# Two transformer layers: differential attention, windowed pooling and gated feed-forward

A Trainium2 kernel in Tile, and a series of changes to it. Each change is traced through the code, then its result is given.

Weights stream in through `raw` tiles, and `split` or a like step turns each operand into a high and a low part, so that `product` and `in_turn` issue three matmuls per pair into one of eight `mm` PSUM banks. Many evictions, softmax steps and transposes are callbacks which `later` puts on a heap by a software `clock`; `run_due` runs them between matmul pairs, and `need` runs them early until given keys are ready. Most 128×128 transposes go through `turned`: 32×32 block transposes on VectorE, a store to DRAM and four strided loads back; part of the first attention block transposes on TensorE instead. Each tag has a fixed number of slots, and a tile returns its slot after its last accessor. Tile places the semaphores, and `tc.issue_after` adds chosen issue orders.

## The inputs

The reference program's inputs, by name, type and shape:

~~~text
x: float32 [1, 512, 1024]
norm1_g: float32 [2, 1024]
w_in: float32 [2, 1024, 6144]
q_norm_g: float32 [2, 128]
k_norm_g: float32 [2, 128]
lam_q1: float32 [2, 128]
lam_k1: float32 [2, 128]
lam_q2: float32 [2, 128]
lam_k2: float32 [2, 128]
subln_g: float32 [2, 256]
pool_w: float32 [2, 4, 256, 256]
pool_scale: float32 [2, 1024]
w_out: float32 [2, 1024, 1024]
norm2_g: float32 [2, 1024]
w_ffn_in: float32 [2, 1024, 5632]
w_ffn_out: float32 [2, 2816, 1024]
~~~

## The kernel

This version passes the check below. Parts that the changes do not touch are left out, as marked.

~~~python
import heapq
import math
from contextlib import ExitStack
import concourse.bass as bass
import concourse.tile as tile
from concourse import mybir
from concourse.masks import make_identity
from concourse._compat import with_exitstack
F32 = mybir.dt.float32
F32R = mybir.dt.float32r
BF16 = mybir.dt.bfloat16
AF = mybir.ActivationFunctionType
ALU = mybir.AluOpType
AX = mybir.AxisListType
PSUM = bass.MemoryType.PSUM
P = 128
D = 1024
S = 512
L = 2
NT = S // P
KD = D // P
QK = 128
VD = 256
CHUNK = 64
ROT = 32
HALF = ROT // 2
THETA = 500000.0
FF = 2816
EPS = 1e-6
WINDOWS = (2, 4, 8, 16)
MASKED = -3.0e38
RAWS, SPLITS = 7, 6
WARM = 8
GROUPS = (0, 4, 8, 12, 16)
PRODUCTS = (1, 4, 5, 6, 2, 7, 3)
LOADS = {1: (0, 0), 4: (1, 4), 5: (1, 0), 2: (0, 4)}
UNITS = {(0, 2): [(-1, 0)], (0, 7): [(-1, 1)], (0, 3): [(-1, 2)], (1, 1): [(-1, 3)],
         (1, 7): [(0, 0)], (1, 3): [(0, 1)], (2, 1): [(0, 2)], (2, 4): [(0, 3)],
         (2, 7): [(1, 0)], (2, 3): [(1, 1)], (3, 1): [(1, 2)], (3, 4): [(1, 3)],
         (3, 7): [(2, 0)], (3, 3): [(2, 1)], (4, 1): [(2, 2)], (4, 7): [(2, 3)]}
ODD = 20
HIDDEN_AT = {ODD: ("m",), 0: ("mj", "u"), 4: ("pr", "m"), 8: ("mj", "u"), 12: ("pr", "m"), 16: ("mj", "u")}
R_QG, R_LAM = 0, 256
ORDER = (3, 2, 1, 0)
SCORE_WAIT, PROB_WAIT, AV_WAIT, NORM_WAIT, MERGE_WAIT = 33600, 25200, 11400, 15000, 15000
QK_AWAY, SCORE_AWAY, PROB_AWAY, AV_AWAY, MERGE_AWAY = 28000, 26000, 32000, 18000, 24000
NORMED, ROTATED, JOINED, GATED, SUMMED, GATE = 7200, 2400, 2400, 4800, 9600, 2400
EARLY_BACK = 9600
HIDDEN_DELAYS = (26000, 28000), (8000, 14000)
def weight_plan():
    plan = []
    def block(name, layer, cols, k0=0, k1=KD):
        for k in range(k0, k1, 2):
            plan.append((name, layer, (k, k + 1), cols))
    def span(*parts):
        return [c for a, n in parts for c in range(a, a + n)]
    def qk(j):
        return span((1024 + 256 * j, 256), (2048 + 256 * j, 256))
    def vg(j):
        return span((3072 + 256 * j, 256), (5120 + 256 * j, 256))
    def ug(j):
        return span((256 * j, 256), (4096 + 256 * j, 256))
    def gate_up(f):
        return span((P * f, 256), (FF + P * f, 256))
    for layer in range(L):
        for i, j in enumerate(ORDER):
            block("w_in", layer, qk(j))
            if i >= 2:
                for cb in range(2):
                    k = 2 * ORDER[i - 2]
                    block("w_out", layer, span((512 * cb, 512)), k, k + 2)
            block("w_in", layer, vg(j))
            if i:
                block("w_in", layer, ug(ORDER[i - 1]))
        block("w_in", layer, ug(ORDER[3]))
        ks = [2 * j + a for j in ORDER[2:] for a in range(2)]
        for d in range(4):
            plan.append(("w_out", layer, ks, span((P * d, P), (P * (d + 4), P))))
        for k in range(4):
            plan.append(("w_ffn_in", layer, (k, k + 4), gate_up(ODD)))
        def out(f0, pairs):
            for i in pairs:
                plan.append(("w_ffn_out", layer, range(f0, f0 + 4), span((256 * i, 256))))
        def quarter(f0, side, k0, h):
            plan.append(("w_ffn_in", layer, (k0 + 2 * h, k0 + 2 * h + 1), gate_up(f0 + 2 * side)))
        for g, f0 in enumerate(GROUPS):
            for n in PRODUCTS:
                for h in range(2 if n in LOADS else 0):
                    quarter(f0, *LOADS[n], h)
                for source, i in UNITS.get((g, n), ()):
                    if source < 0:
                        if not i % 2:
                            block("w_ffn_out", layer, span((256 * i, 512)), ODD, ODD + 2)
                    else:
                        out(GROUPS[source], (i,))
        out(GROUPS[-2], range(4))
        out(GROUPS[-1], range(4))
    return plan
# ... lines 99 to 109 left out
):
    nc = tc.nc
    const = ctx.enter_context(tc.tile_pool(name="const", bufs=1))
    sb = ctx.enter_context(tc.tile_pool(name="sb", bufs=1))
    ps = ctx.enter_context(tc.tile_pool(name="ps", bufs=1, space=PSUM))
    hbm = ctx.enter_context(tc.tile_pool(name="hbm", bufs=1, space=bass.MemoryType.DRAM))
    def mm_ps():
        return ps.tile([P, 512], F32, name="mm", tag="mm", bufs=8)
    s_ps = tr_ps = mm_ps
    const.tile([P, 32], F32, name="pad")
    ident = const.tile([P, P], F32, name="ident")
    tab = const.tile([P, 2 * NT * ROT + 4 * 16], F32, name="tab")
    mhalf = const.tile([P, 4], F32, name="mhalf")
    scale = const.tile([P, 3 * L * KD + 4 * L], F32, name="scale")
    lam_tile = const.tile([P, 3 * L], F32, name="lam")
    neglam = [lam_tile[:, i:i + 1] for i in range(L)]
    l2s = [lam_tile[:, L + 2 * i:L + 2 * i + 2] for i in range(L)]
    cos_t = tab[:, :NT * ROT].rearrange("p (t r) -> p t r", t=NT)
    sin_t = tab[:, NT * ROT:2 * NT * ROT].rearrange("p (t r) -> p t r", t=NT)
    inv_t = tab[:, 2 * NT * ROT:].rearrange("p (j c) -> p j c", j=4)
    for tag, width, bufs in (("ss", 1, 4), ("r", 4, 4), ("ss4", 4, 4), ("st", 2, 4), ("mx", 2, 4), ("rc", 2, 4), ("sso", 1, 4),
                             ("head", 16, 2), ("stats", 24, 2)):
        sb.tile([P, width], F32, name=tag, tag=tag, bufs=bufs)
    sb.tile([P, 4, 4, ROT], F32, name="m12", tag="m12")
    halves = [sb.tile([P, 2, S], F32, name=f"res{i}", tag=f"res{i}") for i in range(KD // 2)]
    res = [halves[d // 2][:, d % 2, :] for d in range(KD)]
    lams = [sb.tile([P, 2, 2, QK], F32, name="lv", tag="up", bufs=2) for i in range(L)]
    sb.tile([P, 16 + S], F32, name="us", tag="us", bufs=2)
    def spread(row):
        return row.partition_broadcast(P)
    rotary, rms_rows = {}, {}
    def gain_column(layer, i):
        k = 3 * L * KD + 4 * layer + i
        return scale[:, k:k + 1]
    def head_gains(layer):
        g = sb.tile([P, 2, S], F32, name="hg", tag="hg")
        rms_rows[layer] = g[:, 1, :]
        cs, sn = rotary[layer] = [g[:, 0, i * VD:(i + 1) * VD].rearrange("p (a t r) -> p a t r", a=2, t=NT) for i in range(2)]
        row = sb.tile([P, 2, ROT], F32, name="gr", tag="m12")
        for a in range(2):
            nc.sync.dma_start(row[:, a, :], spread(rows[layer][R_QG + QK * a:R_QG + QK * a + ROT]))
        for a in range(2):
            def times(to, table, gains):
                nc.gpsimd.tensor_tensor(to, table, gains.unsqueeze(1).broadcast_to(list(table.shape)), op=ALU.mult)
# ... lines 154 to 159 left out
    def lambdas():
        for layer in range(L):
            lam_init = 0.8 - 0.6 * math.exp(-0.3 * layer)
            lv, nl = lams[layer], neglam[layer]
            lp = sb.tile([P, 2, QK], F32, name="lp", tag="qn", bufs=3)
            nc.vector.tensor_mul(lp, lv[:, :, 0, :], lv[:, :, 1, :])
            l2 = l2s[layer]
            nc.vector.tensor_reduce(l2, lp, axis=AX.X, op=ALU.add)
            nc.scalar.activation(l2, l2, AF.Exp)
            nc.vector.tensor_sub(nl, l2[:, 1:2], l2[:, 0:1])
            nc.vector.tensor_scalar_add(nl, nl, -lam_init)
    plan = weight_plan()
    at = [0]
    transfers = []
    def split(hi, lo, src):
        return nc.scalar.copy(hi, src), nc.vector.tensor_sub(lo, src, hi.bitcast(F32))
    def split_half(hi, lo, src):
        half = nc.scalar.activation(hi, src, AF.Copy, scale=0.5)
        return half, nc.vector.scalar_tensor_tensor(lo, src, 0.5, hi.bitcast(F32), op0=ALU.mult, op1=ALU.subtract)
    def loaded():
        i = at[0]
        at[0] += 1
        raw = sb.tile([P, 2, 512], F32, name="raw", tag="raw", bufs=RAWS)
        transfers.append(nc.sync.dma_start(raw.rearrange("p a b -> p (a b)"), wts[i]))
        return raw, i
    made = [None, None]
    def parts(raw, piece_no=None):
        hi = sb.tile([P, 2, 512], F32R, name="whi", tag="whi", bufs=SPLITS)
        lo = sb.tile([P, 2, 512], F32R, name="wlo", tag="wlo", bufs=SPLITS)
        if piece_no is None:
            made[:] = split(hi, lo, raw)
        else:
            nc.scalar.copy(hi, raw)
            made[0] = nc.scalar.activation(lo, raw, AF.Copy, scale=-1.0)
            nc.gpsimd.dma_start(lo.rearrange("p a b -> p (a b)"), wts[piece_no], accum_op=ALU.add)
        return hi, lo
    def rows_of(pair, n=2):
        hi, lo = (x.rearrange("p a b -> p (a b)").rearrange("p (k c) -> p k c", k=n) for x in pair)
        return [(hi[:, k, :], lo[:, k, :]) for k in range(n)]
    def piece(n=2, by_dma=False):
        raw, i = loaded()
        return rows_of(parts(raw, i if by_dma else None), n)
    def wblock(n):
        return [pair for _ in range(n // 2) for pair in piece()]
    clock = [0]
    waiting = []
    count = [0]
    running = [False]
    def later(delay, what):
        heapq.heappush(waiting, (clock[0] + delay, count[0], what))
        count[0] += 1
    def after(delay, what):
        if delay:
            later(delay, what)
        else:
            what()
    def run_due(done=None):
        if running[0]:
            return
        running[0] = True
        while waiting and (waiting[0][0] <= clock[0] if done is None else not done()):
            heapq.heappop(waiting)[2]()
        running[0] = False
        assert done is None or done()
    chain = [None]
    def chained():
        return tc.issue_after(chain[0].ins) if chain[0] is not None else ExitStack()
    def three(acc, a, b, start, stop):
        (ah, al), (bh, bl) = a, b
        check = dict(skip_group_check=True)
        nc.tensor.matmul(acc, lhsT=ah, rhs=bh, start=start, stop=False, **check)
        nc.tensor.matmul(acc, lhsT=ah, rhs=bl, start=False, stop=False, **check)
        last = nc.tensor.matmul(acc, lhsT=al, rhs=bh, start=False, stop=stop, **check)
        clock[0] += 3 * 512
        return last
    def in_turn(acc, pairs, start=True, stop=True):
        for i, (a, b) in enumerate(pairs):
            run_due()
            with chained() if not i else ExitStack():
                last = three(acc, a, b, start and not i, stop and i == len(pairs) - 1)
        chain[0] = last
    def product(acc, pairs):
        n = len(pairs)
        for i, ((ah, al), (bh, bl)) in enumerate(pairs):
            run_due()
            nc.tensor.matmul(acc, lhsT=ah, rhs=bh, start=i == 0, stop=False)
            nc.tensor.matmul(acc, lhsT=ah, rhs=bl, start=False, stop=False)
            last = nc.tensor.matmul(acc, lhsT=al, rhs=bh, start=False, stop=i == n - 1)
            clock[0] += 3 * acc.shape[-1]
        return last
    def transpose(dst, src):
        nc.tensor.transpose(dst, src, ident)
        clock[0] += 2 * P
    def turned(src, n, tag=None, bufs=1, near=None, wait=0, behind=True):
        if near is None:
            near = sb.tile([P, n * P], F32, name="near", tag=tag, bufs=bufs)
        away = hbm.tile([P, n * P], F32, name="away", tag="away", bufs=8)
        nc.vector.transpose(near.rearrange("p (c k j) -> p k c j", c=4, k=n), src.rearrange("p (k c i) -> p k c i", k=n, c=4))
        nc.sync.dma_start(away, near)
        def back():
            for c in range(4):
                nc.sync.dma_start(
                    near[32 * c:32 * (c + 1), :].rearrange("i (q r) -> i q r", q=4),
                    away.rearrange("(q i) (c r) -> c i q r", q=4, c=4)[c])
        def back_behind():
            with tc.issue_after(transfers[-1].ins):
                back()
        if wait:
            later(wait, back_behind if behind else back)
        else:
            back()
        return near.rearrange("p (q k j) -> p k q j", q=4, k=n)
    def squares_of(x):
        return x.rearrange("p k (q j) -> p k q j", q=4)
    def rsqrt_mean(ss, n, width, times=(1.0,), eps=None):
        r = sb.tile([P, width], F32, name="r", tag="r", bufs=4)
        part = width // len(times)
        for i, f in enumerate(times):
            cs = slice(i * part, (i + 1) * part)
            e = EPS / (f * f) if eps is None else eps[i]
            nc.vector.tensor_scalar(r[:, cs], ss[:, cs], 1.0 / (n * f * f), e, op0=ALU.mult, op1=ALU.add)
        nc.gpsimd.tensor_tensor(r, r, mhalf[:, :width], op=ALU.pow)
        return r
    def small(name, width=1):
        return sb.tile([P, width], F32, name=name, tag=name, bufs=4)
    ready = set()
    def need(*keys):
        run_due(lambda: all(k in ready for k in keys))
    def gain(i, k):
        return scale[:, L * KD + i * KD + k:L * KD + i * KD + k + 1]
    def new_xT():
        xh = sb.tile([P, KD, S], F32R, name="xh", tag="xh")
        xl = sb.tile([P, KD, S], F32R, name="xl", tag="xl")
        return xh, xl
    def pair(name, tag, n):
        return [sb.tile([P, n, S], F32R, name=name + part, tag=tag, bufs=2) for part in "hl"]
    def rotate(qn, t, layer):
        cs, sn = rotary[layer]
        both = sb.tile([P, 4, 4, ROT], F32, name="m12", tag="m12")
        def by(to, x, table):
            to, x = (v.rearrange("p (a h) r -> p a h r", a=2) for v in (to, x))
            nc.vector.tensor_mul(to, x, table.unsqueeze(2).broadcast_to(list(x.shape)))
        m1, m2 = both[:, 0], both[:, 1]
        by(m1, qn[:, :, :ROT], cs[:, :, t, :])
        for a in range(2):
            b = (1 - a) * HALF
            here = slice(a * HALF, (a + 1) * HALF)
            by(m2[:, :, here], qn[:, :, b:b + HALF], sn[:, :, t, here])
        nc.vector.tensor_add(qn[:, :, :ROT], m1, m2)
    def token(t):
        return slice(t * P, (t + 1) * P)
    nc.scalar.dma_start(scale, scales)
    cold = sb.tile([P, 512], BF16, name="cold", tag="mt", bufs=3)
    nc.vector.memset(cold, 0.0)
    loaded_table = sb.tile([P, 1], F32, name="table", tag="sso", bufs=4)
# ... lines 315 to 318 left out
    for _ in range(WARM):
        nc.tensor.matmul(warm, lhsT=cold[:, :P], rhs=cold, start=True, stop=True)
    xh, xl = new_xT()
    wraws = [sb.tile([P, 4, 512], F32, name="raw4", tag="qk", bufs=2) for _ in range(2)]
    first_acc = [tr_ps(), tr_ps(), s_ps(), s_ps()]
    squares = [None]
    ones = const.tile([P, 1], F32, name="ones")
    nc.vector.memset(ones, 1.0)
    stats = [None]
    folded = [None]
    def square_pair(src, n=2):
        sq = sb.tile([P, 2, S], F32, name="sq", tag="mj", bufs=2)
        if n == 1:
            nc.scalar.activation(sq, src[0], AF.Square)
        else:
            for a in range(2):
                nc.scalar.activation(sq[:, a, :], src[a], AF.Square)
        if squares[0] is None:
            squares[0] = sq
        else:
            nc.vector.tensor_add(squares[0], squares[0], sq)
    def token_stats(full, bank=mm_ps):
        st = sb.tile([P, 6, NT], F32, name="stats", tag="stats", bufs=2)
        stats[0] = st
        sq = sb.tile([P, S], F32, name="sq2", tag="ta", bufs=2)
        folded[0] = nc.vector.tensor_add(sq, squares[0][:, 0, :], squares[0][:, 1, :])
        squares[0] = None
        ss = bank()[:, :NT]
        for t in range(NT):
            nc.tensor.matmul(ss[:, t:t + 1], lhsT=sq[:, token(t)], rhs=ones, start=True, stop=True)
        nc.vector.tensor_scalar(st[:, 0, :], ss, 1.0 / D, EPS, op0=ALU.mult, op1=ALU.add)
        nc.gpsimd.tensor_tensor(st[:, 1, :], st[:, 0, :], mhalf, op=ALU.pow)
# ... lines 351 to 356 left out
    def first_step(i):
        xr = halves[i]
        wr = wraws[i // 2][:, i % 2 * 2:(i % 2 + 1) * 2, :]
        hi = sb.tile([P, 2, 512], F32R, name="whi", tag="whi", bufs=SPLITS)
        lo = sb.tile([P, 2, 512], F32R, name="wlo", tag="wlo", bufs=SPLITS)
        assert at[0] == i
        at[0] += 1
        for ks in (slice(0, 1), slice(1, 2)) if not i else (slice(0, 2),):
            for to, src in ((wr, wts), (xr, x_t)):
                nc.sync.dma_start(to[:, ks, :], src[i].rearrange("p (a s) -> p a s", a=2)[:, ks, :])
        for ks in ((slice(0, 1), slice(1, 2)) if not i else (slice(0, 2),)):
            with ExitStack() as behind:
                if ks.start:
                    behind.enter_context(tc.issue_after(made.ins))
                if i or ks.start:
                    split(hi[:, ks, :], lo[:, ks, :], wr[:, ks, :])
                else:
                    nc.scalar.copy(hi[:, 0, :], wr[:, 0, :])
# ... lines 375 to 387 left out
    def first_products(t, steps):
        for k, wh, wl in steps:
            ah, al = xh[:, k, token(t)], xl[:, k, token(t)]
            nc.tensor.matmul(first_acc[t], lhsT=ah, rhs=wh, start=not k, stop=False)
            nc.tensor.matmul(first_acc[t], lhsT=ah, rhs=wl, start=False, stop=False)
            nc.tensor.matmul(first_acc[t], lhsT=al, rhs=wh, start=False, stop=k == KD - 1)
            clock[0] += 3 * 512
    steps = [first_step(i) for i in range(KD // 2)]
    k, wh, wl = steps[0][0]
    for a, b in ((xh, wh), (xl, wh), (xh, wl)):
        for t in range(NT):
            nc.tensor.matmul(first_acc[t], lhsT=a[:, 0, token(t)], rhs=b, start=a is xh and b is wh, stop=False)
    clock[0] += 3 * NT * 512
    for step in steps[0][1:] + steps[1]:
        for t in range(NT):
            first_products(t, [step])
    nc.sync.dma_start(tab, tables)
    head_gains(0)
    def spread_rms(layer):
        row = tr_ps()
        for t in range(NT):
            transpose(row[:, token(t)], stats[0][:, 1, t:t + 1].broadcast_to([P, P]))
        nc.scalar.copy(rms_rows[layer], row)
    for layer in range(L):
        lam_init = 0.8 - 0.6 * math.exp(-0.3 * layer)
        if layer:
            head_gains(layer)
        later(81600, lambda layer=layer: spread_rms(layer))
        def x_tok(t):
            return [(xh[:, k, token(t)], xl[:, k, token(t)]) for k in range(KD)]
        def x_all(t0=0, t1=NT):
            return [(xh[:, k, t0 * P:t1 * P], xl[:, k, t0 * P:t1 * P]) for k in range(KD)]
        def cut(pairs, c0, c1):
            return [(h[:, c0:c1], l[:, c0:c1]) for h, l in pairs]
        def attention(j, before, then):
            if before is not None:
                need(*((layer, before, "s", t) for t in range(NT)))
            at_start = not layer and j == ORDER[0]
            roomy = layer and j == ORDER[0]
            norm_eps = {}
            qh, ql = pair("q", "qk", 4)
            mj = sb.tile([P, 2, S], F32, name="mj", tag="mj", bufs=2)
            def v_at(v, t):
                return v[:, t // 2, t % 2 * VD:(t % 2 + 1) * VD]
            def turn(t, qn):
                if at_start and t < 2:
                    tp = tr_ps()
                    for h in range(4):
                        transpose(tp[:, h * P:(h + 1) * P], qn[:, h, :])
                    into, src = [x[:, :, token(t)] for x in (qh, ql)], tp.rearrange("p (h c) -> p h c", h=4)
                else:
                    into, src = [squares_of(x[:, :, token(t)]) for x in (qh, ql)], qn
                nc.scalar.activation(src[:, :2], src[:, :2], AF.Copy, scale=gain_column(layer, 0))
                split(*into, src)
                later(SCORE_WAIT if at_start else SCORE_AWAY, lambda: scores(t))
            def scores(t):
                width = (t + 1) * P
                pr = sb.tile([P, 2, S], F32, name="pr", tag="m" if at_start and t > 1 else "pr", bufs=2)
                prob = [pr[:, c, :width] for c in range(2)]
                st = small("st", 2)
                mx = small("mx", 2)
                for c in range(2):
                    sc = s_ps()
                    product(sc[:, :width], [(
                        (qh[:, c, token(t)], ql[:, c, token(t)]), (qh[:, 2 + c, :width], ql[:, 2 + c, :width]))])
                    nc.vector.memset(sc[:CHUNK, width - CHUNK:width], MASKED)
                    nc.vector.tensor_reduce(mx[:, c:c + 1], sc[:, :width], axis=AX.X, op=ALU.max, negate=True)
                    nc.scalar.activation(prob[c], sc[:, :width], AF.Exp, bias=mx[:, c:c + 1], accum_out=st[:, c:c + 1])
                norm_eps[j, t] = rc = small("rc", 2)
                def joined():
                    nc.vector.reciprocal(rc[:, 1:2], st[:, 1:2])
                    nc.vector.scalar_tensor_tensor(rc[:, 0:1], rc[:, 1:2], st[:, 0:1], neglam[layer], op0=ALU.mult, op1=ALU.mult)
                    nc.vector.scalar_tensor_tensor(prob[0], prob[1], rc[:, 0:1], prob[0], op0=ALU.mult, op1=ALU.add)
                    nc.scalar.activation(rc[:, 1:2], st[:, 0:1], AF.Square, scale=EPS ** 0.5 / (1.0 - lam_init))
                    near = turned(prob[0], t + 1, *(("ta", 2) if roomy else ()), near=None if roomy else prob[1],
                                  wait=EARLY_BACK * at_start, behind=False)
                    wait = PROB_WAIT + (4000 if t == NT - 1 else 0) if at_start else PROB_AWAY
                    later(wait - JOINED, lambda: turn_prob(t, near))
                    ready.add((layer, j, "s", t))
                after(JOINED, joined)
            def turn_prob(t, pr):
                if at_start and t % 2:
                    ah, al = (sb.tile([P, S], F32R, name="a" + p, tag="u", bufs=2) for p in "hl")
                elif roomy and t % 2:
                    both = sb.tile([P, 2, S], F32R, name="a", tag="m", bufs=2)
                    ah, al = both[:, 0, :], both[:, 1, :]
                else:
                    ah, al = (sb.tile([P, S], F32R, name="a" + p, tag="a" + p) for p in "hl")
                width = (t + 1) * P
                split(*(squares_of(x[:, :width].rearrange("p (k c) -> p k c", c=P)) for x in (ah, al)), pr)
                later(AV_WAIT if at_start else AV_AWAY, lambda: weighted(t, ah, al))
            def weighted(t, ah, al):
                if (layer, j, "v", t) not in ready:
                    later(2400, lambda: weighted(t, ah, al))
                    return
                o = mm_ps()[:, :VD]
                product(o, [((ah[:, token(k)], al[:, token(k)]), (v_at(vh, k), v_at(vl, k))) for k in range(t + 1)])
                ss = small("sso")
                m = sb.tile([P, VD], F32, name="mt", tag="mt", bufs=3)
                nc.scalar.activation(m, o, AF.Square, accum_out=ss)
                r = rsqrt_mean(ss, VD, 1, (1.0 - lam_init,), [norm_eps[j, t][:, 1:2]])
                def gated():
                    nc.vector.scalar_tensor_tensor(m, o, r, tb[t // 2][:, t % 2, :], op0=ALU.mult, op1=ALU.mult)
                    ready.add((layer, j, "o", t))
                    if at_start:
                        later(MERGE_WAIT - GATED, lambda: turn_out(t, m))
                    else:
                        near = turned(m, 2, "mt", 3)
                        later(MERGE_AWAY - GATED, lambda: turn_out(t, near))
                after(GATED, gated)
            def turn_out(t, m):
                if at_start:
                    tp = tr_ps()
                    for a in range(2):
                        transpose(tp[:, a * P:(a + 1) * P], m[:, a * P:(a + 1) * P])
                    into, src = mj[:, :, token(t)], tp[:, :VD].rearrange("p (a c) -> p a c", a=2)
                else:
                    into, src = squares_of(mj[:, :, token(t)]), m
                for a in range(2):
                    nc.scalar.activation(into[:, a], src[:, a], AF.Copy, scale=gain_column(layer, 2 + a))
                ready.add((layer, j, "mj", t))
            if not at_start:
                w = wblock(KD)
            held = []
            def evicted(t, acc):
                qn = sb.tile([P, 4, QK], F32, name="qn", tag="qn", bufs=3)
                ss = small("ss4", 4)
                for h in range(4):
                    nc.scalar.activation(qn[:, h, :], acc[:, h * QK:(h + 1) * QK], AF.Square, accum_out=ss[:, h:h + 1])
                r = rsqrt_mean(ss, QK, 4, (QK ** -0.5, 1.0), [stats[0][:, i, t:t + 1] for i in (3, 4)])
                def normed():
                    for h in range(4):
                        nc.scalar.activation(qn[:, h, :], acc[:, h * QK:(h + 1) * QK], AF.Copy, scale=r[:, h:h + 1])
                    after(ROTATED, rotated)
                def rotated():
                    rotate(qn, t, layer)
                    tag = ("us", 2) if at_start or roomy and t % 2 else ("qn", 3)
                    plain = at_start and t < 2
                    near = qn if plain else turned(qn.rearrange("p h c -> p (h c)"), 4, *tag, wait=EARLY_BACK * at_start, behind=False)
                    later((17400 + 5700 * t if at_start else QK_AWAY) - NORMED - ROTATED, lambda: turn(t, near))
                after(NORMED, normed)
            for t in range(NT):
                if at_start:
                    acc = first_acc[t]
                    first_products(t, steps[2])
                    if t == 1:
                        token_stats(True)
                        evicted(*held.pop())
                    first_products(t, steps[3])
# ... lines 537 to 539 left out
                else:
                    acc = mm_ps()
                    product(acc, list(zip(x_tok(t), w)))
                    if layer and j == ORDER[0] and t < 2:
                        held.append((t, acc))
                        if not t:
                            continue
                        token_stats(True, s_ps)
                        evicted(*held.pop(0))
                evicted(t, acc)
                if t == 1 and then is not None:
                    then()
            if before is not None:
                need(*((layer, before, "o", t) for t in range(NT)))
            vh, vl = pair("v", "v", 2)
            tb = [sb.tile([P, 2, VD], F32, name="tb", tag="tb", bufs=2) for _ in range(2)]
            with tc.issue_after(folded[0].ins) if at_start else ExitStack():
                w = wblock(KD)
            if at_start:
                with tc.issue_after(transfers[-1].ins):
                    for i in range(L):
                        nc.sync.dma_start(lams[i].rearrange("p a b c -> p (a b c)"), spread(rows[i][R_LAM:R_LAM + 4 * QK]))
            for t in range(NT):
                acc = mm_ps()
                product(acc, list(zip(x_tok(t), w)))
                rms = stats[0][:, 1, t:t + 1]
                nc.scalar.activation(v_at(vh, t), acc[:, :VD], AF.Copy, scale=rms)
                nc.vector.scalar_tensor_tensor(
                    v_at(vl, t), acc[:, :VD], rms, v_at(vh, t).bitcast(F32), op0=ALU.mult, op1=ALU.subtract)
                nc.scalar.activation(tb[t // 2][:, t % 2, :], acc[:, VD:], AF.Tanh, scale=stats[0][:, 2, t:t + 1])
                nc.scalar.activation(tb[t // 2][:, t % 2, :], tb[t // 2][:, t % 2, :], AF.Copy, bias=1.0)
                ready.add((layer, j, "v", t))
                if at_start and t == 1:
                    lambdas()
            return mj
        def pool_weights(j):
            raw = sb.tile([P, 2, VD], F32, name="pwr", tag="raw", bufs=RAWS)
            nc.scalar.dma_start(raw.rearrange("p a b -> p (a b)"), pool_w[layer, j])
            both = sb.tile([P, 2, 2, VD], F32R, name="pw", tag="pw")
            hi, lo = both[:, 0], both[:, 1]
            split(hi, lo, raw)
            return [(hi[:, a, :], lo[:, a, :]) for a in range(2)]
        def windowed(j, c, acc, uh, ul):
            window = WINDOWS[j]
            up = sb.tile([P, 16 + S], F32, name="up", tag="up", bufs=2)
# ... lines 585 to 587 left out
            while step < window:
                cur = sb.tile([P, 16 + S], F32, name="us", tag="us", bufs=2)
# ... lines 590 to 592 left out
            head = sb.tile([P, 16], F32, name="head", tag="head", bufs=2)
            nc.vector.tensor_mul(head, prev[:, 16:32], inv_t[:, j, :])
            nc.vector.scalar_tensor_tensor(
                prev[:, 32:], prev[:, 32:], 1.0 / window, up[:, 32:], op0=ALU.mult, op1=ALU.subtract)
            nc.vector.tensor_sub(prev[:, 16:32], head, up[:, 16:32])
            def rounded():
                split(uh[:, c, :], ul[:, c, :], prev[:, 16:])
                ready.add((layer, j, "u", c))
            after(SUMMED, rounded)
        def merged(j, mj, mh, ml):
# ... lines 603 to 610 left out
            for c in range(2):
                acc = mm_ps()
                product(acc, list(zip(cut(w, VD + c * P, VD + (c + 1) * P), x_all())))
                ta = sb.tile([P, S], F32, name="ta", tag="ta", bufs=2)
                nc.vector.tensor_mul(ta, acc, rms_rows[layer])
                gates.append(ta)
                def bent(c=c, ta=ta):
                    nc.scalar.activation(ta, ta, AF.Tanh, scale=0.5)
                    ready.add((layer, j, "g", c))
                after(GATE, bent)
            need(*((layer, j, "mj", t) for t in range(NT)), *((layer, j, x, c) for x in "ug" for c in range(2)))
            for c in range(2):
                y = mm_ps()
# ... lines 624 to 629 left out
        def add_out(d, acc, cs=slice(0, S)):
            return nc.vector.tensor_add(res[d][:, cs], acc, res[d][:, cs])
        def cols(pairs, i):
            return cut(pairs, i * P, (i + 1) * P)
        class Sets:
            def __init__(self):
                self.xh, self.xl = new_xT()
                self.raw = []
                self.made = {}
            def put(self, i):
                g = [gain(2 * layer + 1, d) for d in (i, i + 4)]
                raw = sb.tile([P, 2, S], F32, name="xg", tag=("u", "pr")[i // 2], bufs=2)
                self.raw.append(raw)
                for a in range(2):
                    nc.scalar.activation(raw[:, a, :], res[i + 4 * a], AF.Copy, scale=g[a])
                hi, lo = ([x[:, i, :], x[:, i + 4, :]] for x in (self.xh, self.xl))
                for a in range(2):
                    split(hi[a], lo[a], raw[:, a, :])
                square_pair([res[i], res[i + 4]])
            def sums(self):
                t1 = [sb.tile([P, 4, VD], F32R, name="xt" + p, tag="v", bufs=2) for p in "hl"]
                two = [sb.tile([P, 2, 4, VD], F32R, name="xr" + p, tag="qk", bufs=2) for p in "hl"]
# ... lines 652 to 663 left out
            def third(self):
                for i, raw in enumerate(self.raw):
                    split(*(x[:, i, :] for x in self.made[7]), raw[:, 0, VD:])
            def fourth(self):
                for i, raw in enumerate(self.raw):
                    split(self.xh[:, i, VD:], self.xl[:, i, VD:], raw[:, 1, :VD])
            def of(self, n):
                if n in self.made:
                    return self.made[n]
                ks, cs = {1: (0, 0), 2: (4, 0), 3: (4, VD), 4: (0, VD)}[n]
                return [x[:, ks:ks + 4, cs:cs + VD] for x in (self.xh, self.xl)]
        def project_out(j):
            w = []
            for d in range(KD):
                if not d % 4:
                    w = piece()
                acc = mm_ps()
                product(acc, [(cols(w, d % 4)[a], (ms[j][0][:, a, :], ms[j][1][:, a, :])) for a in range(2)])
                add_out(d, acc)
# ... lines 683 to 696 left out
        class Hidden:
            def __init__(self, f0, tag):
                self.f0 = f0
                self.parts = [sb.tile([P, 2, 2, VD], F32R, name="f" + p, tag=tag, bufs=2) for p in "hl"]
                self.h = {}
                for i in range(2):
                    hidden[f0 + i] = [x[:, :, i, :] for x in self.parts]
            def put(self, half, t, gate, up):
                if half not in self.h:
                    self.h[half] = sb.tile([P, 2, 2, P], F32, name="h", tag="tb", bufs=2)
                h = self.h[half]
                n = 2 * half + t
                th = sb.tile([P, VD], F32, name="th", tag="mt", bufs=3)
# ... lines 710 to 713 left out
                if t:
                    back, done = HIDDEN_DELAYS[self.f0 >= GROUPS[-1] and self.f0 < ODD]
                    near = turned(h.rearrange("p i t c -> p (i t c)"), 4, ("up", "us")[half], 2, wait=back)
                    later(back + done, lambda: self.back(half, near))
            def back(self, half, near):
                with tc.issue_after(made[0].ins), tc.issue_after(made[1].ins):
                    split(*(squares_of(x[:, half].rearrange("p i c -> p (i c)").rearrange("p (k c) -> p k c", c=P))
                            for x in self.parts), near)
                ready.add((layer, self.f0, half))
        def odd_group(x):
# ... lines 724 to 734 left out
            for t in range(NT):
                to.put(t // 2, t % 2, accs[t][:, :VD], accs[t][:, VD:])
        def out_unit(d, w, f0, n, end=False):
            need(*((layer, f, half) for f in range(f0, f0 + n, 2) for half in range(2)))
            spans = [slice(0, S)] if not end or d < KD - 1 else [slice(0, VD), slice(VD, S)]
# ... lines 740 to 753 left out
        def odd_units(i):
            if not i % 2:
                odd_piece[0] = piece()
            for a in range(2):
                out_unit(2 * i + a, cols(odd_piece[0], 2 * (i % 2) + a), ODD, 2)
        def pair_units(f0, i, end=False):
            w = piece(4)
            for a in range(2):
                out_unit(2 * i + a, cols(w, a), f0, 4, end)
        def group(g, x):
# ... lines 764 to 767 left out
            def temp(tag, bufs=1):
                return sb.tile([P, 512], F32, name="c" + tag, tag=tag, bufs=bufs)
            def prepare(n):
# ... lines 771 to 777 left out
                for h in range(2):
# ... lines 779 to 782 left out
                    elif n == 6:
                        made_of = sb.tile([P, 2, 512], F32, name="s2", tag=("pw", "hg")[h])
# ... lines 785 to 792 left out
                    sets[n].append(parts(made_of))
            def multiply(n, to, start=True):
                xs = x.of(n)
                for h in range(2):
                    w = rows_of(sets[n][h])
                    for t in range(2):
                        in_turn(to[t], [(tuple(p[:, 2 * h + k, token(t)] for p in xs), w[k]) for k in range(2)],
                                start and not h)
# ... lines 801 to 838 left out
        def next_x(i):
            nonlocal xh, xl
            if not i:
                xh, xl = new_xT()
            for d in (2 * i, 2 * i + 1):
                g = gain(2 * layer + 2, d)
                nc.scalar.activation(xh[:, d, :], res[d], AF.Copy, scale=g)
                nc.vector.scalar_tensor_tensor(xl[:, d, :], res[d], g, xh[:, d, :].bitcast(F32), op0=ALU.mult, op1=ALU.subtract)
            square_pair([res[2 * i], res[2 * i + 1]])
        ms, mjs = {}, {}
        def mix(i):
            j = ORDER[i]
            if i == 2:
                need(*((layer, ORDER[3], "s", t) for t in range(NT)))
                ms[j] = pair("m", "qk", 4)
            else:
                ms[j] = pair("m", "m", 2)
            merged(j, mjs[j], *ms[j])
# ... lines 857 to 870 left out
        for i in range(4):
            pair_units(GROUPS[-1], i, layer == L - 1)
            if layer < L - 1:
                next_x(i)
    assert at[0] == len(plan) and not waiting
def constants():
    import numpy as np
# ... lines 878 to 882 left out
    def by_token(a):
        return a.reshape(NT, P, ROT).transpose(1, 0, 2).reshape(P, NT * ROT)
# ... lines 885 to 889 left out
def kernel(**inputs):
# ... lines 891 to 914 left out
    args = [nc.dram_tensor(k, v.shape, mybir.dt.from_np(v.dtype), kind="ExternalInput").ap() for k, v in arrays.items()]
    args.append(nc.dram_tensor("out_0", (KD, P, S), F32, kind="ExternalOutput").ap())
# ... lines 917 to 921 left out
~~~

## The check

Each version is built for the chip and then run in the instruction-level simulator with its race detector on. The run must end, and the outputs must be finite and agree with the reference within bounds. A version can fail by a data race (a PSUM bank conflict among them), a semaphore race, a deadlock, NaN or inf, wrong values, a read of memory that it has not written, or a refusal by the build. The simulator fills memory that was never written with NaN and refuses most reads of bytes that still belong to an earlier tile. Tile gives a tile its slot at its first write; tiles of one tag take their slots in the order in which the code first writes them, while other ready work may be reordered; a deadlock over slots is found when the kernel is built.

## Change 1, to the kernel above

~~~diff
--- before.py
+++ after.py
@@ -45,7 +45,6 @@
 SCORE_WAIT, PROB_WAIT, AV_WAIT, NORM_WAIT, MERGE_WAIT = 33600, 25200, 11400, 15000, 15000
 QK_AWAY, SCORE_AWAY, PROB_AWAY, AV_AWAY, MERGE_AWAY = 28000, 26000, 32000, 18000, 24000
 NORMED, ROTATED, JOINED, GATED, SUMMED, GATE = 7200, 2400, 2400, 4800, 9600, 2400
-EARLY_BACK = 9600
 HIDDEN_DELAYS = (26000, 28000), (8000, 14000)
 def weight_plan():
     plan = []
@@ -250,7 +249,7 @@
     def transpose(dst, src):
         nc.tensor.transpose(dst, src, ident)
         clock[0] += 2 * P
-    def turned(src, n, tag=None, bufs=1, near=None, wait=0, behind=True):
+    def turned(src, n, tag=None, bufs=1, near=None, wait=0):
         if near is None:
             near = sb.tile([P, n * P], F32, name="near", tag=tag, bufs=bufs)
         away = hbm.tile([P, n * P], F32, name="away", tag="away", bufs=8)
@@ -265,7 +264,7 @@
             with tc.issue_after(transfers[-1].ins):
                 back()
         if wait:
-            later(wait, back_behind if behind else back)
+            later(wait, back_behind)
         else:
             back()
         return near.rearrange("p (q k j) -> p k q j", q=4, k=n)
@@ -430,7 +429,7 @@
             def v_at(v, t):
                 return v[:, t // 2, t % 2 * VD:(t % 2 + 1) * VD]
             def turn(t, qn):
-                if at_start and t < 2:
+                if at_start:
                     tp = tr_ps()
                     for h in range(4):
                         transpose(tp[:, h * P:(h + 1) * P], qn[:, h, :])
@@ -459,13 +458,18 @@
                     nc.vector.scalar_tensor_tensor(rc[:, 0:1], rc[:, 1:2], st[:, 0:1], neglam[layer], op0=ALU.mult, op1=ALU.mult)
                     nc.vector.scalar_tensor_tensor(prob[0], prob[1], rc[:, 0:1], prob[0], op0=ALU.mult, op1=ALU.add)
                     nc.scalar.activation(rc[:, 1:2], st[:, 0:1], AF.Square, scale=EPS ** 0.5 / (1.0 - lam_init))
-                    near = turned(prob[0], t + 1, *(("ta", 2) if roomy else ()), near=None if roomy else prob[1],
-                                  wait=EARLY_BACK * at_start, behind=False)
-                    wait = PROB_WAIT + (4000 if t == NT - 1 else 0) if at_start else PROB_AWAY
-                    later(wait - JOINED, lambda: turn_prob(t, near))
+                    if at_start:
+                        later(PROB_WAIT + (4000 if t == NT - 1 else 0) - JOINED, lambda: turn_prob(t, prob[0]))
+                    else:
+                        near = turned(prob[0], t + 1, *(("ta", 2) if roomy else ()), near=None if roomy else prob[1])
+                        later(PROB_AWAY - JOINED, lambda: turn_prob(t, near))
                     ready.add((layer, j, "s", t))
                 after(JOINED, joined)
             def turn_prob(t, pr):
+                if at_start:
+                    tp = tr_ps()
+                    for k in range(t + 1):
+                        transpose(tp[:, token(k)], pr[:, token(k)])
                 if at_start and t % 2:
                     ah, al = (sb.tile([P, S], F32R, name="a" + p, tag="u", bufs=2) for p in "hl")
                 elif roomy and t % 2:
@@ -474,7 +478,10 @@
                 else:
                     ah, al = (sb.tile([P, S], F32R, name="a" + p, tag="a" + p) for p in "hl")
                 width = (t + 1) * P
-                split(*(squares_of(x[:, :width].rearrange("p (k c) -> p k c", c=P)) for x in (ah, al)), pr)
+                if at_start:
+                    split(ah[:, :width], al[:, :width], tp[:, :width])
+                else:
+                    split(*(squares_of(x[:, :width].rearrange("p (k c) -> p k c", c=P)) for x in (ah, al)), pr)
                 later(AV_WAIT if at_start else AV_AWAY, lambda: weighted(t, ah, al))
             def weighted(t, ah, al):
                 if (layer, j, "v", t) not in ready:
@@ -521,9 +528,8 @@
                     after(ROTATED, rotated)
                 def rotated():
                     rotate(qn, t, layer)
-                    tag = ("us", 2) if at_start or roomy and t % 2 else ("qn", 3)
-                    plain = at_start and t < 2
-                    near = qn if plain else turned(qn.rearrange("p h c -> p (h c)"), 4, *tag, wait=EARLY_BACK * at_start, behind=False)
+                    tag = ("us", 2) if roomy and t % 2 else ("qn", 3)
+                    near = qn if at_start else turned(qn.rearrange("p h c -> p (h c)"), 4, *tag)
                     later((17400 + 5700 * t if at_start else QK_AWAY) - NORMED - ROTATED, lambda: turn(t, near))
                 after(NORMED, normed)
             for t in range(NT):
~~~

In the first attention block, the change replaces the remaining DRAM round trips of `qn` and `prob[0]` with tensor-engine transposes into PSUM, and removes `EARLY_BACK` and `behind`. Two things are to be checked: whether the three `qn` slots and eight `mm` banks are freed in an order that lets every later tile be written, and whether `ah` and `al` split from `tp` have the block layout `weighted` reads.

The `qn` tag is first written by four `qn` tiles, then by `lp` twice from `lambdas`: six tiles on three slots, so three releases are needed. `qn` of t is last read by the four transposes in `turn(t)`. `normed`, `rotated` and `turn` of t = 0, 1, 2 use nothing made from the fourth `qn` or from `lp`, so these releases come unaided. For banks, suppose all four `first_acc` are still unread: four of the eight remain. The `v` loop's `acc` is emptied by its own evictions, and every `tp` of `turn` is emptied by the `split` in the callback that fills it. So `turn(0)` gets a bank and the fourth `qn` its slot. In `turn_prob` the `split` for t = 2 and 3 waits until `weighted(0)` and `weighted(1)` have read the earlier `ah` and `al`. Until then these two `tp` keep two banks, and the other six serve `o` and the next block's `acc`, whose release needs neither `tp`.

In `turn_prob`, `transpose(tp[:, token(k)], pr[:, token(k)])` puts block k at columns 128k to 128k + 127, keys on partitions and queries along the columns. `split(ah[:, :width], al[:, :width], tp[:, :width])` copies these columns one for one, and all `width` = 128(t+1) of them were written. `weighted` takes `ah[:, token(k)]` as `lhsT` against `v_at(vh, k)`, so keys meet keys.

Verdict: it passes the check.

Result: the version passed the check.

## Change 2, on top of change 1

~~~diff
--- before.py
+++ after.py
@@ -429,7 +429,7 @@
             def v_at(v, t):
                 return v[:, t // 2, t % 2 * VD:(t % 2 + 1) * VD]
             def turn(t, qn):
-                if at_start:
+                if at_start and t < 2:
                     tp = tr_ps()
                     for h in range(4):
                         transpose(tp[:, h * P:(h + 1) * P], qn[:, h, :])
~~~

The change limits the tensor-engine transpose in `turn` to the first two token tiles of the first attention block, sending the other two through the `squares_of` branch. Two things are to be checked: whether the `qn` that `rotated` hands to `turn` for `t >= 2` is already transposed, and whether its shape agrees with the `squares_of` views of `qh` and `ql` in `split`.

`rotated` has `near = qn if at_start else turned(...)`, so in this block all four token tiles reach `turn` as the rotated `qn` itself: tokens on the partitions, channels along the columns. For t = 0, 1 the TensorE branch transposes it. For t = 2, 3 the other branch sets `src` to `qn`, and no line on this path transposes anything.

`qn` is [128, 4, 128] and the `squares_of` views are [128, 4, 4, 32]. Each head gives 128 elements per partition on both sides, in the same order, so `split` copies without rearranging. Columns 256 to 511 of `qh` and `ql` then hold tokens on the partitions. The preceding `scale=gain_column(layer, 0)` is a per-partition channel gain, and here it multiplies tokens.

`scores` contracts `qh[:, c, token(t)]` with `qh[:, 2 + c, :width]` over the partitions. For t = 2, 3 the query side has tokens there, while key columns 0 to 255 have channels. The products are no query-key scores, so tokens 256 to 511 get wrong probabilities and wrong outputs.

Verdict: it gives wrong values.

Result: the version gave wrong values.

~~~text
output 0 (1, 512, 1024): relative error 5.368e-01 (under 2e-2 is asked for); farthest at (0, 306, 593): -24.103832244873047 for 12.749497413635254
~~~

## Change 3, to the kernel above

~~~diff
--- before.py
+++ after.py
@@ -489,20 +489,11 @@
                 def gated():
                     nc.vector.scalar_tensor_tensor(m, o, r, tb[t // 2][:, t % 2, :], op0=ALU.mult, op1=ALU.mult)
                     ready.add((layer, j, "o", t))
-                    if at_start:
-                        later(MERGE_WAIT - GATED, lambda: turn_out(t, m))
-                    else:
-                        near = turned(m, 2, "mt", 3)
-                        later(MERGE_AWAY - GATED, lambda: turn_out(t, near))
+                    near = turned(m, 2, "mt", 3, wait=EARLY_BACK * at_start)
+                    later(MERGE_AWAY - GATED, lambda: turn_out(t, near))
                 after(GATED, gated)
             def turn_out(t, m):
-                if at_start:
-                    tp = tr_ps()
-                    for a in range(2):
-                        transpose(tp[:, a * P:(a + 1) * P], m[:, a * P:(a + 1) * P])
-                    into, src = mj[:, :, token(t)], tp[:, :VD].rearrange("p (a c) -> p a c", a=2)
-                else:
-                    into, src = squares_of(mj[:, :, token(t)]), m
+                into, src = squares_of(mj[:, :, token(t)]), m
                 for a in range(2):
                     nc.scalar.activation(into[:, a], src[:, a], AF.Copy, scale=gain_column(layer, 2 + a))
                 ready.add((layer, j, "mj", t))
~~~

In the first attention block, the change moves the transpose of the gated output `m` from the tensor engine to `turned`, with a delayed return and the `MERGE_AWAY` delay. Two things are to be checked: whether the three `mt` slots shared by `m` and `near` are freed without waiting on later writes to that tag, and whether `back_behind`, ordered after `transfers[-1]`, closes no cycle with those slots.

`gated(t)` now calls `turned(m, 2, "mt", 3, ...)`. Its `near` takes an `mt` slot at its first write, `nc.vector.transpose`, and that instruction is also the last reader of `m`. So `m` of t keeps its slot until `near` of t has one.

Count `clock` from entry into the block. The next block's `need` on the `"s"` keys runs `joined` for t = 0, 1, 2 at 76544, 78080 and 81408; `turn_prob` follows at 99840, 101376 and 104448, and `weighted` is due 11400 later each time: 111240, 112776, 115848. `weighted(0)` runs at 112128 and ends at 112896, so `gated(0)` is due at 117696. `weighted(1)` runs in the same `run_due`, and `weighted(2)` one pair later, at 115968.

Three `m` therefore hold all three slots when `near` of t = 0 wants one. The first `m` waits for the transpose that writes this `near`; the other two wait for their own `near` tiles, which come after it in the tag. The circle is closed. No `back_behind` of these tiles is involved, since the transpose before it never starts: a deadlock.

Verdict: it deadlocks.

Result: the version deadlocked.

~~~text
DeadlockException: Deadlock detected!
Tile up_2328 (needed by I-2329, InstMemset from kernel.py::576) is waiting for a slot of tag 'up' (without tag= or offset=, a tile's tag is its name) of pool 'sb' (bufs=2); all of that tag's slots are held by up_1393, up_1465.
Tile us_1402 (needed by I-1403, InstMemset from kernel.py::581) is waiting for a slot of tag 'us' (without tag= or offset=, a tile's tag is its name) of pool 'sb' (bufs=2); all of that tag's slots are held by us_1396, us_1399.
Tile near_876 (needed by I-878, InstStreamTranspose from kernel.py::257) is waiting for a slot of tag 'mt' of pool 'sb' (bufs=3); all of that tag's slots are held by mt_830, mt_847, mt_866.
[cut]
~~~

## Change 4, to the kernel above

~~~diff
--- before.py
+++ after.py
@@ -42,7 +42,7 @@
 HIDDEN_AT = {ODD: ("m",), 0: ("mj", "u"), 4: ("pr", "m"), 8: ("mj", "u"), 12: ("pr", "m"), 16: ("mj", "u")}
 R_QG, R_LAM = 0, 256
 ORDER = (3, 2, 1, 0)
-SCORE_WAIT, PROB_WAIT, AV_WAIT, NORM_WAIT, MERGE_WAIT = 33600, 25200, 11400, 15000, 15000
+SCORE_WAIT, PROB_WAIT, AV_WAIT = 33600, 25200, 11400
 QK_AWAY, SCORE_AWAY, PROB_AWAY, AV_AWAY, MERGE_AWAY = 28000, 26000, 32000, 18000, 24000
 NORMED, ROTATED, JOINED, GATED, SUMMED, GATE = 7200, 2400, 2400, 4800, 9600, 2400
 EARLY_BACK = 9600
@@ -250,7 +250,7 @@
     def transpose(dst, src):
         nc.tensor.transpose(dst, src, ident)
         clock[0] += 2 * P
-    def turned(src, n, tag=None, bufs=1, near=None, wait=0, behind=True):
+    def turned(src, n, tag=None, bufs=1, near=None, wait=0):
         if near is None:
             near = sb.tile([P, n * P], F32, name="near", tag=tag, bufs=bufs)
         away = hbm.tile([P, n * P], F32, name="away", tag="away", bufs=8)
@@ -265,7 +265,7 @@
             with tc.issue_after(transfers[-1].ins):
                 back()
         if wait:
-            later(wait, back_behind if behind else back)
+            later(wait, back_behind)
         else:
             back()
         return near.rearrange("p (q k j) -> p k q j", q=4, k=n)
@@ -460,7 +460,7 @@
                     nc.vector.scalar_tensor_tensor(prob[0], prob[1], rc[:, 0:1], prob[0], op0=ALU.mult, op1=ALU.add)
                     nc.scalar.activation(rc[:, 1:2], st[:, 0:1], AF.Square, scale=EPS ** 0.5 / (1.0 - lam_init))
                     near = turned(prob[0], t + 1, *(("ta", 2) if roomy else ()), near=None if roomy else prob[1],
-                                  wait=EARLY_BACK * at_start, behind=False)
+                                  wait=EARLY_BACK * at_start)
                     wait = PROB_WAIT + (4000 if t == NT - 1 else 0) if at_start else PROB_AWAY
                     later(wait - JOINED, lambda: turn_prob(t, near))
                     ready.add((layer, j, "s", t))
@@ -489,20 +489,11 @@
                 def gated():
                     nc.vector.scalar_tensor_tensor(m, o, r, tb[t // 2][:, t % 2, :], op0=ALU.mult, op1=ALU.mult)
                     ready.add((layer, j, "o", t))
-                    if at_start:
-                        later(MERGE_WAIT - GATED, lambda: turn_out(t, m))
-                    else:
-                        near = turned(m, 2, "mt", 3)
-                        later(MERGE_AWAY - GATED, lambda: turn_out(t, near))
+                    near = turned(m, 2, "mt", 3, wait=EARLY_BACK * at_start)
+                    later(MERGE_AWAY - GATED, lambda: turn_out(t, near))
                 after(GATED, gated)
             def turn_out(t, m):
-                if at_start:
-                    tp = tr_ps()
-                    for a in range(2):
-                        transpose(tp[:, a * P:(a + 1) * P], m[:, a * P:(a + 1) * P])
-                    into, src = mj[:, :, token(t)], tp[:, :VD].rearrange("p (a c) -> p a c", a=2)
-                else:
-                    into, src = squares_of(mj[:, :, token(t)]), m
+                into, src = squares_of(mj[:, :, token(t)]), m
                 for a in range(2):
                     nc.scalar.activation(into[:, a], src[:, a], AF.Copy, scale=gain_column(layer, 2 + a))
                 ready.add((layer, j, "mj", t))
@@ -521,9 +512,9 @@
                     after(ROTATED, rotated)
                 def rotated():
                     rotate(qn, t, layer)
-                    tag = ("us", 2) if at_start or roomy and t % 2 else ("qn", 3)
+                    tag = ("us", 2) if roomy and t % 2 else ("qn", 3)
                     plain = at_start and t < 2
-                    near = qn if plain else turned(qn.rearrange("p h c -> p (h c)"), 4, *tag, wait=EARLY_BACK * at_start, behind=False)
+                    near = qn if plain else turned(qn.rearrange("p h c -> p (h c)"), 4, *tag, wait=EARLY_BACK * at_start)
                     later((17400 + 5700 * t if at_start else QK_AWAY) - NORMED - ROTATED, lambda: turn(t, near))
                 after(NORMED, normed)
             for t in range(NT):
~~~

The change sends the first attention block's gated output through `turned`, orders its delayed returns behind `transfers[-1]`, and moves its rotated `near` tiles from `us` to `qn`. Two things are to be checked: whether the three `qn` slots can serve `qn`, `near` and `lp` in first-write order without a circular wait, and whether the `mt` slots are freed when each return waits behind `transfers[-1]`.

On `qn` the first writes are four `qn`, `near` for t = 2 and 3, then `lp` twice: eight tiles on three slots, so five releases. `turn(0)` and `turn(1)` free two by TensorE transposes, which need no `qn` slot. They serve the fourth `qn` and the first `near`. The two block transposes then free `qn` of t = 2, 3, and `turn(2)` frees the first `near`. That makes five, with no circle.

On `mt`, `near` of the gated output is first written by the `nc.vector.transpose` that is the last reader of `m`. With `clock` counted from entry into the block, the next block's `need` on the `"s"` keys draws the `joined` calls together, and `weighted` for t = 0, 1, 2 falls due at 111240, 112776 and 115848. The first ends at 112896, putting `gated(0)` at 117696; the third starts at 115968.

Three `m` thus hold three slots before any `near`. The first `near` waits for a slot; the first `m` waits for that `near`'s transpose, and the other two for later `near` tiles. Nothing moves on this tag, and none of its returns behind `transfers[-1]` is reached: a deadlock.

Verdict: it deadlocks.

Result: the version deadlocked.

~~~text
DeadlockException: Deadlock detected!
Tile us_1402 (needed by I-1403, InstMemset from kernel.py::581) is waiting for a slot of tag 'us' (without tag= or offset=, a tile's tag is its name) of pool 'sb' (bufs=2); all of that tag's slots are held by us_1396, us_1399.
Tile up_2328 (needed by I-2329, InstMemset from kernel.py::576) is waiting for a slot of tag 'up' (without tag= or offset=, a tile's tag is its name) of pool 'sb' (bufs=2); all of that tag's slots are held by up_1393, up_1465.
Tile near_876 (needed by I-878, InstStreamTranspose from kernel.py::257) is waiting for a slot of tag 'mt' of pool 'sb' (bufs=3); all of that tag's slots are held by mt_830, mt_847, mt_866.
[cut]
~~~
